# A change to a kernel

A Trainium2 kernel in raw Bass. Each change is traced through the code before it is run; then its result is given, and at the end why.

## The inputs

From the reference program:

~~~python
D_MODEL = 1024
BATCH = 1
SEQ = 128
DEPTH = 2
DEC_BATCH = 1
DEC_SEQ = 512
PAST_LEN = 128
GRID_W = 64
RMS_EPS = 1e-6
LN_EPS = 1e-5
N_MOD = 6
N_BRANCH = 3
RW_HEADS = 8
RW_HEAD_DIM = 64
RW_WIDTH = RW_HEADS * RW_HEAD_DIM
RW_LORA_W = 64
RW_LORA_A = 64
RW_LORA_G = 128
RW_GN_EPS = 64e-5
RW_SIZES = (RW_WIDTH, RW_WIDTH, RW_WIDTH, RW_LORA_W, RW_LORA_W, RW_LORA_A, RW_LORA_A, RW_LORA_G)
RW_COLS = sum(RW_SIZES)
CONV_WIDTH = 512
CONV_KERNEL = 31
ATT_HEADS = 8
ATT_KV_HEADS = 2
ATT_GROUP = ATT_HEADS // ATT_KV_HEADS
HEAD_DIM = 64
ROT_HALF = HEAD_DIM // 2
ROPE_THETA = 10000.0
Q_BLOCK = 128
PEER_HEADS = 8
PEER_N_KEYS = 128
PEER_N_EXPERTS = PEER_N_KEYS * PEER_N_KEYS
PEER_KEY_DIM = 128
PEER_HALF = PEER_KEY_DIM // 2
PEER_TOPK = 16
PEER_CHUNK = 128
IN_SIZES = (RW_COLS, 2 * CONV_WIDTH, ATT_HEADS * HEAD_DIM, ATT_KV_HEADS * HEAD_DIM, ATT_KV_HEADS * HEAD_DIM, N_BRANCH * D_MODEL)
IN_COLS = sum(IN_SIZES)
~~~

The reference program's inputs, by name, type and shape:

~~~text
x_prompt: float32 [1, 128, 1024]
x_sample: float32 [1, 512, 1024]
c: float32 [1, 1024]
cache_k: float32 [1, 2, 128, 2, 64]
cache_v: float32 [1, 2, 128, 2, 64]
state_wkv: float32 [1, 2, 2, 8, 64, 64]
c_ctx: float32 [1024]
w_mod: float32 [2, 1024, 6144]
b_mod: float32 [2, 6144]
w_in: float32 [2, 1024, 6784]
shift_mu_prev: float32 [2, 1920]
shift_mu_next: float32 [2, 1920]
rw_w0: float32 [2, 2, 512]
rw_w2: float32 [2, 2, 64, 512]
rw_a0: float32 [2, 2, 512]
rw_a2: float32 [2, 2, 64, 512]
rw_g2: float32 [2, 128, 512]
rw_k_k: float32 [2, 512]
rw_k_a: float32 [2, 512]
rw_r_k: float32 [2, 512]
rw_gn_w: float32 [2, 512]
rw_gn_b: float32 [2, 512]
w_out_rwkv: float32 [2, 512, 1024]
conv_w: float32 [2, 31, 512]
conv_b: float32 [2, 512]
conv_ln_w: float32 [2, 512]
conv_ln_b: float32 [2, 512]
w_out_conv: float32 [2, 512, 1024]
q_norm: float32 [2, 64]
k_norm: float32 [2, 64]
w_out_attn: float32 [2, 512, 1024]
w_o: float32 [2, 1024, 1024]
peer_wq: float32 [2, 1024, 1024]
peer_keys: float32 [2, 8, 2, 128, 64]
peer_u: float32 [2, 16384, 1024]
peer_v: float32 [2, 16384, 1024]
~~~

## The kernel

This version passes the check below. Parts that the changes do not touch are left out, as marked.

~~~python
from contextlib import ExitStack
import numpy as np
import concourse.bass as bass
from concourse import mybir
F32 = mybir.dt.float32
U32 = mybir.dt.uint32
ALU = mybir.AluOpType
ACT = mybir.ActivationFunctionType
AX = mybir.AxisListType.X
ds = bass.ds
P = 128
D = 1024
KD = D // P
DEPTH = 2
CTX, LAT = 128, 512
NTOK = CTX + LAT
TILES = NTOK // P
NMOD = 6
W = 512
HD = 64
HEADS = 8
PAIRS = HEADS // 2
# ... lines 23 to 30 left out
EXPERTS, KEYS, TOPK = 16384, 128, 16
# ... lines 32 to 40 left out
PROJECTED = ((COL_CONV, 512), (COL_CONV + 512, 512), (0, 512), (512, 512), (1024, 512), (COL_Q, 512), (COL_KV, 256), (COL_LORA, 384))
# ... lines 42 to 45 left out
    def __init__(self, engine, semaphore, base=0):
        self.engine, self.semaphore, self.base, self.n = engine, semaphore, base, 0
# ... lines 48 to 55 left out
class Marks:
    def __init__(self, *names):
        self.names = names
    def after(self, name, turn=0):
        return turn * len(self.names) + self.names.index(name) + 1
    def all(self, turns):
        return turns * len(self.names)
# ... lines 63 to 82 left out
def modulation_load(sp, t, s, layer, chunks, weights, bias, q):
# ... lines 84 to 89 left out
    sp.dma_start(bias[q % n][:, :], t.dram["b_mod"][layer, 0:1, c * 512:(c + 1) * 512]).then_inc(loaded[q % n], 16)
def modulation_product(nc, pe, t, s, chunks, weights, bias, q):
# ... lines 92 to 99 left out
    nc.tensor.matmul(out, t.ones[0:1, 0:2], bias[q % n][0:1, :], start=False, stop=True).then_inc(s["mod_product"], 1)
# ... lines 101 to 111 left out
def modulation_copy(nc, act, t, s, rows, q):
# ... lines 113 to 115 left out
    nc.scalar.copy(rows[q % 2][0:2, :], t.bank[4 + q % 2][0:2, :]).then_inc(s["mod_copied"], 1)
def modulation_store(nc, act, t, s, chunks, q):
    act.wait_ge(s["mod_spread"], q + 1)
    which, half = chunks[q] // 2, chunks[q] % 2
    if modulation_is_gate(chunks[q]):
        for c in range(2):
            nc.scalar.copy(t.gate_rows[:, which // 3, c, half * 512:half * 512 + 512], t.bank[6 + c]).then_inc(s["mod_stored"], 1)
    else:
        columns = t.bank[6][:, 0:8].rearrange("p (j c) -> p j c", c=2)
        target = t.mod[:, chunks[q] * 4:chunks[q] * 4 + 4, :]
        if which in (1, 4):
            nc.scalar.activation(target, columns, ACT.Identity, bias=t.ones[:, 0:1]).then_inc(s["mod_stored"], 1)
        else:
            nc.scalar.copy(target, columns).then_inc(s["mod_stored"], 1)
def modulation_stage(nc, t, s, before, layer):
    chunks = range(4)
    with ExitStack() as mem:
        weights = [mem.enter_context(nc.sbuf_tensor(f"modulation_weights{b}", [P, KD, 512], F32)) for b in range(4)]
        bias = [mem.enter_context(nc.sbuf_tensor(f"modulation_bias{b}", [1, 512], F32)) for b in range(4)]
        rows = [mem.enter_context(nc.sbuf_tensor(f"modulation_rows{b}", [2, 512], F32)) for b in range(2)]
# ... lines 136 to 167 left out
def norm_stage(nc, t, s, before, which, layer):
    with ExitStack() as mem:
        square = mem.enter_context(nc.sbuf_tensor(f"square{which}", [P, D], F32))
        total = mem.enter_context(nc.sbuf_tensor(f"square_sum{which}", [P, TILES], F32))
        root = mem.enter_context(nc.sbuf_tensor(f"rms_root{which}", [P, TILES], F32))
        inverse = mem.enter_context(nc.sbuf_tensor(f"rms_inverse{which}", [P, TILES], F32))
        normed = [mem.enter_context(nc.sbuf_tensor(f"normed{which}_{b}", [P, D], F32)) for b in range(2)]
        turned = t.bank[0:4]
# ... lines 176 to 184 left out
        if not which:
            @block.sync
            def _(sp):
                for c in range(2):
                    at, m = PROJECTED[c]
# ... lines 190 to 196 left out
        def _(act):
            for i in range(TILES):
                if i:
                    act.wait_ge(s["squared"], i)
                nc.scalar.activation(square[:, :], t.x[:, i, :], ACT.Square, accum_out=total[:, i:i + 1]).then_inc(s["squared"], 1)
            act.wait_ge(s["mean"], 1)
            nc.scalar.activation(root[:, :], total[:, :], ACT.Sqrt).then_inc(s["root"], 1)
            for i in range(TILES):
                act.wait_ge(s["turned"], 2 * i + 2)
                for k in range(4):
                    last = nc.scalar.activation(t.h[:, 4 + k, i * P:(i + 1) * P], turned[2 * (i % 2) + 1][:, k * P:(k + 1) * P],
                                                ACT.Identity, bias=t.mod[:, which * KD + 4 + k, min(i, 1):min(i, 1) + 1],
                                                scale=t.mod[:, (which + 1) * KD + 4 + k, min(i, 1):min(i, 1) + 1])
# ... lines 210 to 212 left out
        def _(pe):
            for i in range(TILES):
                pe.wait_ge(s["normed"], i + 1)
                for half in range(2):
# ... lines 217 to 221 left out
                    last.then_inc(s["turned"], 1)
        @block.vector
        def _(dve):
            dve.wait_ge(s["squared"], TILES)
            nc.vector.tensor_scalar(total[:, :], total[:, :], 1.0 / D, RMS_EPS, ALU.mult, ALU.add).then_inc(s["mean"], 1)
            dve.wait_ge(s["root"], 1)
            nc.vector.reciprocal(inverse[:, :], root[:, :]).then_inc(s["inverse"], 1)
            dve.wait_ge(s["inverse"], 1)
            def modulate(i):
                dve.wait_ge(s["turned"], 2 * i + 1)
# ... lines 232 to 236 left out
            for i in range(TILES):
                if i >= 2:
                    dve.wait_ge(s["turned"], 2 * (i - 1))
# ... lines 240 to 246 left out
def project_stage(nc, t, s, before, layer):
    BANKS = 6
    with ExitStack() as mem:
        def sbuf(name, *shape):
            return mem.enter_context(nc.sbuf_tensor("conv_" + name, [P, *shape], F32))
# ... lines 252 to 254 left out
        taps, rows = sbuf("taps", 4, TAPS), sbuf("rows", 3, 4)
        acc = sbuf("acc", 4, CONV_SPAN)
        variance, inverse = sbuf("variance", NTOK), sbuf("inverse", NTOK)
# ... lines 258 to 261 left out
        CONV_A, CONV_GATE, RKV, LORA = 0, 1, 2, 7
        chunks = PROJECTED
        units = [(c, j, g) for c in (CONV_A, CONV_GATE) for j in range(4) for g in range(2)]
# ... lines 265 to 330 left out
        def _(pe):
            def means():
                pe.wait_ge(s["convolved"], 4 * TAPS)
                for g in range(2):
                    at, m = span(g)
# ... lines 336 to 363 left out
        def _(act):
            for n in range(VECTORS, len(units)):
# ... lines 366 to 372 left out
                if n == first_lora + 5:
                    act.wait_ge(s["scaled"], 4)
# ... lines 375 to 379 left out
                if units[n][0] == CONV_GATE:
                    nc.scalar.activation(target(n), t.bank[n % BANKS][:, 0:width(n)], ACT.Sigmoid).then_inc(s["scalar_emptied"], 1)
                else:
                    nc.scalar.copy(target(n), t.bank[n % BANKS][:, 0:width(n)]).then_inc(s["scalar_emptied"], 1)
            act.wait_ge(s["scalar_emptied"], len(units) - VECTORS)
        @block.vector
        def _(dve):
            for at in (0, CTX + 1, LORA_W - 1):
                nc.vector.memset(t.lora[:, :, at:at + 1], 0.0).then_inc(s["padded"], 1)
            for at in (0, HALF_TAPS + CTX, CONV_W - HALF_TAPS):
                nc.vector.memset(t.conv_in[:, :, at:at + HALF_TAPS], 0.0).then_inc(s["padded"], 1)
# ... lines 391 to 397 left out
            for j in range(4):
                for g, (lo, m) in enumerate(GROUPS):
# ... lines 400 to 408 left out
            for g, (lo, m) in enumerate(GROUPS):
                dve.wait_ge(s["mean"], g + 1)
                at, _ = span(g)
                nc.vector.scalar_tensor_tensor(out=centred[:, :, lo:lo + m], in0=stat_bank[g][:, 0:m].unsqueeze(1).to_broadcast([P, 4, m]),
                                               scalar=-1.0 / W, in1=acc[:, :, at:at + m], op0=ALU.mult, op1=ALU.add).then_inc(s["centred"], 1)
            for g, (lo, m) in enumerate(GROUPS):
                dve.wait_ge(s["variance"], g + 1)
                nc.vector.tensor_scalar(variance[:, lo:lo + m], stat_bank[g][:, 0:m], 1.0 / W, LN_EPS, ALU.mult, ALU.add
# ... lines 417 to 419 left out
            done.step(nc.vector.reciprocal(inverse[:, :], variance[:, :]))
            done.step(nc.vector.tensor_tensor(centred[:, :, :], centred[:, :, :], inverse[:, :].unsqueeze(1).to_broadcast([P, 4, NTOK]), ALU.mult))
            for j in range(4):
                nc.vector.tensor_scalar(centred[:, j, :], centred[:, j, :], rows[:, 1, j:j + 1], rows[:, 2, j:j + 1], ALU.mult, ALU.add
                                        ).then_inc(s["scaled"], 1)
            dve.wait_ge(s["scaled"], 4)
            dve.wait_ge(s["sigmoid"], 1)
            done.step(nc.vector.tensor_tensor(t.y_conv[:, :, :], centred[:, :, :], square[:, :, :], ALU.mult))
PROJECT = ("loaded0", "loaded1", "product", "scalar_emptied", "vector_emptied", "zeroed", "zero_stored",
           "stored0", "stored1", "stored2", "stored3", "gated", "padded", "taps_loaded", "convolved", "mean", "squared", "variance",
           "centred", "with_eps", "root", "scaled", "sigmoid", "vector_steps")
def qk_stage(nc, t, s, before, layer):
    with ExitStack() as mem:
        def sbuf(name, *shape):
            return mem.enter_context(nc.sbuf_tensor("qk_" + name, [P, *shape], F32))
        square = t.inputs_ahead[:, 0:TILES * 640].rearrange("p (t n) -> p t n", t=TILES)
        total, root, inverse = (sbuf(n, TILES * 10) for n in ("total", "root", "inverse"))
        gain, rope = sbuf("gain", 640), sbuf("rope", 4, 2, HD)
        rotated = sbuf("rotated", 640)
        keys = sbuf("keys", TILES + 1, 2, P)
        block = mem.enter_context(nc.Block())
        gate_rows, gate_banks, gate_bank = t.y_rw, t.bank[6:8], t.bank[5]
# ... lines 442 to 444 left out
        def _(sp):
# ... lines 446 to 451 left out
            sp.dma_start(keys[:, TILES, 0, :], t.dram["cache_k"][layer, :, :]).then_inc(s["cache_loaded"], 16)
# ... lines 453 to 465 left out
        def _(act):
            nc.scalar.activation(square[:, :, :], t.qkv[:, :, 0:640], ACT.Square).then_inc(s["squared"], 1)
            act.wait_ge(s["vector_steps"], 2)
            nc.scalar.activation(root[:, :], total[:, :], ACT.Sqrt).then_inc(s["root"], 1)
            for b in range(2):
                act.wait_ge(s["gate_product"], b + 1)
                nc.scalar.copy(gate_rows[:, b, CTX:NTOK], gate_banks[b][:, :]).then_inc(s["gate_emptied"], 1)
            for i in range(TILES + 1):
                act.wait_ge(s["turned"], i + 1)
                nc.scalar.copy(t.keys[:, :, i * P:(i + 1) * P],
                               t.bank[i % 2][:, 0:2 * P].rearrange("p (v n) -> p v n", v=2)).then_inc(s["copied"], 1)
                if i < TILES:
                    act.wait_ge(s["q_turned"], i + 1)
                    nc.scalar.copy(t.q_turned[:, :, i * P:(i + 1) * P], t.bank[2 + i % 2].rearrange("p (j n) -> p j n", j=PAIRS)).then_inc(s["q_copied"], 1)
                if i == 0:
                    act.wait_ge(s["gate_product"], 3)
                    nc.scalar.copy(gate_rows[:, 0:2, 0:CTX], gate_bank[:, 0:2 * P].rearrange("p (b n) -> p b n", b=2)).then_inc(s["gate_emptied"], 1)
            act.wait_ge(s["copied"], TILES + 1)
# ... lines 484 to 486 left out
        def _(pe):
# ... lines 488 to 493 left out
            for b in range(2):
                lo, m = GROUPS[0]
                for k in range(KD):
                    last = nc.tensor.matmul(gate_bank[:, b * P:(b + 1) * P], t.gate_weights[:, b, k, :], t.h[:, k, lo:lo + m], start=(k == 0), stop=(k == KD - 1))
            last.then_inc(s["gate_product"], 1)
            for i in range(TILES + 1):
                pe.wait_ge(s["keys_ready"], 3 * (i + 1) if i < TILES else 3 * TILES + 2)
                if i >= 2:
                    pe.wait_ge(s["copied"], i - 1)
                for v in range(2):
                    last = nc.tensor.transpose(t.bank[i % 2][:, v * P:(v + 1) * P], keys[:, i, v, :], t.ident[:, :])
                last.then_inc(s["turned"], 1)
                if i < TILES:
                    if i >= 2:
                        pe.wait_ge(s["q_copied"], i - 1)
                    for j in range(PAIRS):
                        last = nc.tensor.transpose(t.bank[2 + i % 2][:, j * P:(j + 1) * P], t.qkv[:, i, j * P:(j + 1) * P], t.ident[:, :])
                    last.then_inc(s["q_turned"], 1)
        @block.vector
        def _(dve):
            done = Steps(dve, s["vector_steps"])
            groups = total[:, :].rearrange("p (t g) -> p t g", t=TILES)
            dve.wait_ge(s["squared"], 1)
            done.step(nc.vector.tensor_reduce(groups, square[:, :, :].rearrange("p t (g e) -> p t g e", e=HD), AX, ALU.add))
            done.step(nc.vector.tensor_scalar(total[:, :], total[:, :], 1.0 / HD, RMS_EPS, ALU.mult, ALU.add))
            dve.wait_ge(s["root"], 1)
            done.step(nc.vector.reciprocal(inverse[:, :], root[:, :]))
            all_heads = t.qkv[:, :, 0:640].rearrange("p t (g e) -> p t g e", e=HD)
            done.step(nc.vector.tensor_tensor(all_heads, all_heads, inverse[:, :].rearrange("p (t g) -> p t g", t=TILES).unsqueeze(3)
                                              .to_broadcast([P, TILES, 10, HD]), ALU.mult))
            dve.wait_ge(s["loaded"], 48)
            done.step(nc.vector.tensor_tensor(t.qkv[:, :, 0:640], t.qkv[:, :, 0:640],
                                              gain[:, :].unsqueeze(1).to_broadcast([P, TILES, 640]), ALU.mult))
            dve.wait_ge(s["cache_loaded"], 16)
            for i in range(TILES + 1):
                if 0 < i < TILES:
                    x = t.qkv[:, i, 0:640]
                    halves = x.rearrange("p (g h c e) -> p g h c e", g=10, h=2, c=2)
                    out = rotated[:, :].rearrange("p (g h c e) -> p g h c e", g=10, h=2, c=2)
                    sin = rope[:, i - 1, 1, :].rearrange("p (h c e) -> p h c e", h=2, c=2)
                    for c in range(2):
                        done.step(nc.vector.tensor_tensor(out[:, :, :, c, :], halves[:, :, :, 1 - c, :],
                                                          sin[:, :, c, :].unsqueeze(1).to_broadcast([P, 10, 2, 16]), ALU.mult))
                    done.step(nc.vector.tensor_tensor(heads(x), heads(x), rope[:, i - 1, 0, :].unsqueeze(1).to_broadcast([P, 10, HD]), ALU.mult))
                    done.step(nc.vector.tensor_tensor(x, x, rotated[:, :], ALU.add))
                if i < TILES:
                    nc.vector.tensor_copy(keys[:, i, 0, :], t.qkv[:, i, 512:640]).then_inc(s["keys_ready"], 1)
                    own = t.qkv[:, i, 512:640]
                else:
                    own = keys[:, i, 0, :]
                for v in range(2):
                    nc.vector.tensor_copy(keys[:, i, 1, v * HD:(v + 1) * HD], own[:, (1 - v) * HD:(2 - v) * HD]).then_inc(s["keys_ready"], 1)
            dve.wait_ge(s["keys_ready"], 3 * TILES + 2)
QK = ("gate_first", "gate_loaded", "gate_product", "gate_emptied", "gate_stored", "q_turned", "q_copied", "loaded", "cache_loaded", "stored", "squared", "root", "turned", "copied", "keys_ready", "vector_steps")
# ... lines 548 to 582 stand in the diff
            first = 2 * (i + 1)
            if h < 6:
                b = first + h // 3
                return [(gate_bank[:, 0:LAT], b % GATE_PLACES, k, GROUPS[1]) for k in range(KD)[h % 3 * 3:h % 3 * 3 + 3]]
            return [(gate_bank[:, (h - 6) * P:(h - 5) * P], (first + h - 6) % GATE_PLACES, k, GROUPS[0]) for k in range(KD)]
        @block.sync
        def _(sp):
            sp.dma_start(mu_lora[:, :, :], t.dram["mu_lora"][layer, :, :, :]).then_inc(s["mu_loaded"], 16)
            sp.dma_start(t.mu[:, :, :], t.dram["mu_rows"][layer, :, :].partition_broadcast(P)).then_inc(s["mu_rows_loaded"], 16)
            sp.dma_start(t.gate_weights[:, 0:2, :, :].rearrange("p b k n -> p b (k n)"),
                         t.dram["w_gate"][layer, GATE_PLACES:GATE_PLACES + 2, :, :, :].rearrange("b p k n -> p b (k n)")).then_inc(s["gate_loaded"], 16)
            for i in range(TILES):
                sp.wait_ge(s["gate_emptied"], 3 * (i + 1))
                pair, slot = i + 1, (i + 1) % 2
                sp.dma_start(t.dram["gate_scratch"][2 * pair:2 * pair + 2, :, :].rearrange("b p n -> p b n"), gate_rows[:, slot * 2:slot * 2 + 2, :]
                             ).then_inc(gate_stored[slot], 16)
            sp.wait_ge(s["mu_rows_loaded"], 16)
            sp.wait_ge(gate_stored[0], 32)
            sp.wait_ge(gate_stored[1], 48)
        @block.gpsimd
        def _(pool):
# ... lines 604 to 635 stand in the diff
                    pe.wait_ge(s["gate_emptied"], 3 * i + h // 3)
                for out, place, k, (lo, m) in gate_part(i, h):
# ... lines 638 to 668 stand in the diff
                out = t.lora_mixed[:, j, lo:lo + m]
                shifted.step(nc.vector.tensor_scalar(out, t.lora[:, j, at:at + m], mu_lora_own[:, j:j + 1], None, ALU.mult))
# ... lines 671 to 699 stand in the diff
        def _(act):
            def empty_gates(i, n):
                act.wait_ge(s["gate_product"], 3 * i + n + 1)
                if n == 0 and i >= 2:
                    act.wait_ge(gate_stored[(i + 1) % 2], 16 * (i // 2))
                slot = (i + 1) % 2 * 2
                if n < 2:
                    nc.scalar.copy(gate_rows[:, slot + n, CTX:NTOK], gate_bank[:, 0:LAT]).then_inc(s["gate_emptied"], 1)
# ... lines 708 to 730 stand in the diff
RW_BLOCKS = 12
def rwkv_inputs_stage(nc, t, s, before, layer):
    VECTOR = Marks("own", "from_prev", "from_next", "shift_sum", "z", "kk", "rk", "rk_row", "kk_sum", "kk_eps", "a0", "a1", "w0", "w1",
                   "rk_sum", "bonus", "kk_inverse", "kk_done", *[f"{n}{d}" for d in range(2) for n in ("removal", "factor", "key")])
    SCALAR = Marks("kk_square", "kk_root", "a0", "a1", "gate", "decay_sigmoid0", "decay_sigmoid1", "decay0", "decay1")
    W0, A0, K_K, K_A, R_K = 0, 2, 4, 5, 6
    with ExitStack() as mem:
        def sbuf(name, *shape):
            return mem.enter_context(nc.sbuf_tensor("rw_in_" + name, [P, *shape], F32))
        rows, mu = sbuf("rows", 7, W), t.mu
        mu_own = sbuf("mu_own", 3 * W)
        w2, a2, g2 = sbuf("w2", W), sbuf("a2", W), sbuf("g2", W)
        lora = t.lora_mixed
        cur, prev, following = sbuf("cur", 3 * W), sbuf("prev", 3 * W), sbuf("next", 3 * W)
        z = sbuf("z", 4, W)
        extra = sbuf("extra", 2, W)
        per = [sbuf(f"direction{d}", 3, W) for d in range(2)]
        square, rk, a = sbuf("square", W), sbuf("rk", W), sbuf("a", 2, W)
        total, root, inverse, dot = (sbuf(n, HEADS) for n in ("total", "root", "inverse", "dot"))
        lora_tile = sbuf("lora_tile", 3, P)
        gate_weights = [sbuf(f"gate_weights{b}", KD, P) for b in range(2)]
        gate_rows = t.y_rw
        GATES_HERE = GATE_BLOCKS - GATES_BESIDE_ATTENTION
        block = mem.enter_context(nc.Block())
        gate_loaded = (s["gate_loaded0"], s["gate_loaded1"])
        gate_stored = (s["gate_stored0"], s["gate_stored1"], s["gate_stored2"], s["gate_stored3"])
        stores = (s["z_stored"], s["extra_stored"], s["per0_stored"], s["per1_stored"])
        @block.sync
        def _(sp):
            def load(i):
                for k, buffer in enumerate((prev, cur, following)):
                    sp.dma_start(buffer[:, :], t.dram["rkv_scratch"][ds(i * CORE_ROWS + k, P), :]).then_inc(s["tile_loaded"], 16)
            def store(i):
                at = ds(i * P, P)
                sp.wait_ge(s["vector"], VECTOR.after("kk_done", i))
                sp.sem_inc(s["loads_allowed"], 1)
                sp.dma_start(t.dram["rw_scratch"][at, 0:4, :], z[:, :, :]).then_inc(stores[0], 16)
                for d in range(2):
                    sp.wait_ge(s["vector"], VECTOR.after(f"key{d}", i))
                    sp.sem_inc(s["loads_allowed"], 1)
                    sp.wait_ge(s["scalar"], SCALAR.after(f"decay{d}", i))
                    sp.sem_inc(s["loads_allowed"], 1)
                    sp.dma_start(t.dram["rw_scratch"][at, 6 + 3 * d:9 + 3 * d, :], per[d][:, :, :]).then_inc(stores[2 + d], 16)
                sp.wait_ge(s["scalar"], SCALAR.after("gate", i))
                sp.sem_inc(s["loads_allowed"], 1)
                sp.dma_start(t.dram["rw_scratch"][at, 4:6, :], extra[:, :, :]).then_inc(stores[1], 16)
# ... lines 777 to 780 left out
            with sp.Fori(1, TILES) as i:
                sp.wait_ge(s["vector"], VECTOR.after("z", i - 1))
# ... lines 783 to 807 left out
        def _(pe):
# ... lines 809 to 816 left out
            def products(i):
                pe.wait_ge(s["lora_taken"], i + 1)
                if i:
                    pe.wait_ge(s["vector"], VECTOR.after("w1", i - 1))
                    pe.wait_ge(s["scalar"], SCALAR.after("gate", i - 1))
# ... lines 822 to 839 left out
        def _(act):
# ... lines 841 to 843 left out
            def empty(b):
# ... lines 845 to 847 left out
                nc.scalar.copy(gate_rows[:, b % 4, CTX:NTOK], t.bank[5 + b % 2][:, 0:LAT])
                nc.scalar.copy(gate_rows[:, b % 4, 0:CTX], t.bank[7][:, 0:CTX]).then_inc(s["gate_emptied"], 1)
            nc.scalar.copy(lora_tile[:, :, :], lora[:, :, 0:P]).then_inc(s["lora_taken"], 1)
            for i in range(TILES):
                empty(2 * i)
                act.wait_ge(s["vector"], VECTOR.after("kk", i))
                nc.scalar.activation(square[:, :], z[:, 3, :], ACT.Square).then_inc(s["scalar"], 1)
                act.wait_ge(s["vector"], VECTOR.after("kk_eps", i))
                nc.scalar.activation(root[:, :], total[:, :], ACT.Sqrt).then_inc(s["scalar"], 1)
                if i + 1 < TILES:
                    act.wait_ge(s["products"], i + 1)
                    nc.scalar.copy(lora_tile[:, :, :], lora[:, :, (i + 1) * P:(i + 2) * P]).then_inc(s["lora_taken"], 1)
                for d in range(2):
                    act.wait_ge(s["vector"], VECTOR.after(f"a{d}", i))
# ... lines 862 to 865 left out
                nc.scalar.copy(extra[:, 1, :], t.bank[4][:, :]).then_inc(s["scalar"], 1)
                empty(2 * i + 1)
                for d in range(2):
                    act.wait_ge(s["vector"], VECTOR.after(f"w{d}", i))
                    nc.scalar.activation(per[d][:, 0, :], per[d][:, 0, :], ACT.Sigmoid).then_inc(s["scalar"], 1)
                for d in range(2):
                    act.wait_ge(s["scalar"], SCALAR.after(f"decay_sigmoid{d}", i))
# ... lines 873 to 876 left out
        def _(dve):
# ... lines 878 to 882 left out
            def spread(ap):
                return ap.unsqueeze(2).to_broadcast([P, HEADS, HD])
            def tile(i, repeated):
                done = Steps(dve, s["vector"], i * len(VECTOR.names))
# ... lines 887 to 902 left out
                dve.wait_ge(s["scalar"], SCALAR.after("kk_square", i))
                done.step(v.tensor_reduce(total[:, :], heads(square[:, :]), AX, ALU.add))
                done.step(v.tensor_scalar(total[:, :], total[:, :], KK_EPS, None, ALU.add))
# ... lines 906 to 916 left out
                dve.wait_ge(s["scalar"], SCALAR.after("kk_root", i))
                done.step(v.reciprocal(inverse[:, :], root[:, :]))
                done.step(v.tensor_tensor(heads(kk), heads(kk), spread(inverse[:, :]), ALU.mult))
                for d in range(2):
                    dve.wait_ge(s["scalar"], SCALAR.after(f"a{d}", i))
# ... lines 922 to 929 left out
def wkv_stage(nc, t, s, before, layer):
    QUADS = 2
# ... lines 932 to 934 left out
    HB = P // 2
    BLOCKS = (slice(0, HB), slice(HB, P))
    FIRST, SECOND = (BLOCKS[0], BLOCKS[1]), (BLOCKS[1], BLOCKS[0])
    with ExitStack() as mem:
        def sbuf(name, *shape):
            return mem.enter_context(nc.sbuf_tensor("wkv_" + name, [P, *shape], F32))
# ... lines 941 to 948 left out
        turned = [both(f"turned{q}", 2, 4, P) for q in range(QUADS)]
        scale = [both(f"scale{b}", PAIRS, 2) for b in range(2)]
        state, first_state, start = both("state", PAIRS, HD), both("first_state", PAIRS, HD), both("start", PAIRS, P)
        inverse = [both(f"inverse{b}", 2, 4, HB) for b in range(2)]
# ... lines 953 to 1022 left out
        def _(pe):
# ... lines 1024 to 1037 left out
            def turn(n, half, d):
                i, p = n // 2, n % 2 * 2 + half
                if half:
                    if n:
                        wait("rhs_copied", d, n)
                else:
                    wait("factored", d, i + 1)
                    wait("scale_done", d, i + 1)
                    if n > 1:
                        wait("state_done", d, n - 1)
                    elif n:
                        wait("inv_ready", d, 1)
                for j in range(4):
                    source = query[d][:, j, :] if j < 2 else key[i % 2][d][:, j - 2, :]
                    last = nc.tensor.transpose(pass_bank(d, 1 - half)[:, j * P:(j + 1) * P], source[:, p * P:(p + 1) * P], t.ident[:, :])
                last.then_inc(signal("turned", d), 1)
# ... lines 1054 to 1197 left out
        def _(act):
            def wait(name, d, n):
                act.wait_ge(signal(name, d), n)
            def exponentials(i, d):
                wait("summed", d, i + 1)
                nc.scalar.activation(query[d][:, 1, :], pass_bank(d, 0), ACT.Exp)
                nc.scalar.activation(key[i % 2][d][:, 0, :], pass_bank(d, 0), ACT.Exp, scale=-1.0).then_inc(signal("sum_read", d), 1)
                wait("before_done", d, i + 1)
                nc.scalar.activation(query[d][:, 0, :], query[d][:, 0, :], ACT.Exp).then_inc(signal("exps_done", d), 1)
# ... lines 1207 to 1210 left out
            def copy_turned(n, half, d):
                wait("turned", d, 2 * n + half + 1)
                nc.scalar.copy(turned[n % 2][d][:, half, :, :], pass_bank(d, 1 - half).rearrange("p (j n) -> p j n", j=4)).then_inc(signal("turn_copied", d), 1)
            def copy_right_side(n, d):
                wait("rhs", d, n + 1)
                nc.scalar.copy(rhs[d][:, :, :], heads(pass_bank(d, 0)[:, 0:4 * HD])).then_inc(signal("rhs_copied", d), 1)
            def copy_first(n, d):
                wait("u_first", d, n + 1)
                nc.scalar.copy(u[d][FIRST[d], :, :], heads(pass_bank(d, 0)[FIRST[d], 0:4 * HD])).then_inc(signal("u_first_copied", d), 1)
            def copy_second(n, d):
                wait("u", d, n + 1)
                nc.scalar.copy(u[d][SECOND[d], :, :], heads(pass_bank(d, 0)[SECOND[d], 0:4 * HD])).then_inc(signal("u_copied", d), 1)
            def copy_out(n, d):
# ... lines 1224 to 1226 left out
                nc.scalar.copy(out[n % 2][d][:, :], pass_bank(d, 1)[:, 0:4 * HD]).then_inc(signal("out_copied", d), 1)
# ... lines 1228 to 1254 left out
        def _(dve):
# ... lines 1256 to 1264 left out
            def factors(i, d):
                wait("exps_done", d, i + 1)
                keys = key[i % 2][d]
# ... lines 1268 to 1270 left out
                v.tensor_tensor(keys[:, 0, :], keys[:, 0, :], own[d][:, 1, :], ALU.mult).then_inc(signal("factored", d), 1)
# ... lines 1272 to 1277 left out
            def begin_inverse(n):
                for d in range(2):
                    wait("masked", d, 4 * n + 4)
                    for rows in BLOCKS:
                        v.tensor_tensor(inverse[n % 2][d][rows, 1, :, :], gram[d][n % 2][rows, :, 0, rows],
                                        block_masks[d][rows, 0, :].unsqueeze(1).to_broadcast([HB, 4, HB]), ALU.mult).then_inc(signal("paired", d), 1)
                for d in range(2):
                    wait("side", d, n + 1)
                    v.tensor_tensor(inverse[n % 2][d][:, 0, :, :], blocks(pass_bank(d, 1)[:, 0:4 * HB]),
                                    block_masks[1 - d][:, 0, :].unsqueeze(1).to_broadcast([P, 4, HB]), ALU.mult).then_inc(signal("paired", d), 1)
# ... lines 1288 to 1386 left out
def rwkv_output_stage(nc, t, s, before, layer):
    VECTOR = Marks("sum", "head_sum", "mean", "centred", "head_square", "eps", "inverse", "normed", "weighted", "biased", "bonus", "y")
    SCALAR = Marks("square", "root")
    chunks = range(4, 2 * NMOD)
    with ExitStack() as mem:
        def sbuf(name, *shape):
            return mem.enter_context(nc.sbuf_tensor("rw_out_" + name, [P, *shape], F32))
        def both(name, *shape):
            return [sbuf(f"{name}{b}", *shape) for b in range(2)]
        rows = sbuf("rows", 2, W)
        outs, extra, y = both("outs", 2, W), both("extra", 2, W), both("y", W)
        o, square = sbuf("o", W), sbuf("square", W)
        total, root, inverse = (sbuf(n, HEADS) for n in ("total", "root", "inverse"))
        gates, out_weights, product = both("gates", 2, NTOK), both("out_weights", 2, 4, P), sbuf("product", LAT)
# ... lines 1401 to 1410 left out
        def _(sp):
            def load_branch(n):
# ... lines 1413 to 1417 left out
                sp.dma_start(gates[n % 2][:, :, :], t.dram["gate_scratch"][3 * n + 1:3 * n + 3, :, :].rearrange("r p n -> p r n")).then_inc(gates_loaded[n % 2], 16)
            def load_tile(i):
                if i >= 2:
                    sp.wait_ge(s["vector"], VECTOR.after("y", i - 2))
                at = slice(i * P, (i + 1) * P)
# ... lines 1423 to 1435 left out
        def _(pe):
# ... lines 1437 to 1451 left out
            def turn(i):
                pe.wait_ge(s["vector"], VECTOR.after("y", i))
                if i:
                    pe.wait_ge(s["y_copied"], i)
                for j in range(4):
                    last = nc.tensor.transpose(turn_bank[:, j * P:(j + 1) * P], y[i % 2][:, j * P:(j + 1) * P], t.ident[:, :])
                last.then_inc(s["turned"], 1)
# ... lines 1459 to 1483 left out
        def _(dve):
# ... lines 1485 to 1488 left out
            def turn(i):
                dve.wait_ge(s["turned"], i + 1)
                v.tensor_copy(t.y_rw[:, :, i * P:(i + 1) * P], turn_bank.rearrange("p (j n) -> p j n", j=4)).then_inc(s["y_copied"], 1)
# ... lines 1492 to 1532 left out
def merge_stage(nc, t, s, before, layer):
    BANKS = 8
    FIRST = 2
    with ExitStack() as mem:
        def sbuf(name, *shape):
            return mem.enter_context(nc.sbuf_tensor("merge_" + name, [P, *shape], F32))
        gates, out_weights = sbuf("gates", KD, NTOK), sbuf("out_weights", KD, 4, P)
# ... lines 1540 to 1543 left out
        units = [(i, g) for i in range(KD) for g in range(2)]
# ... lines 1545 to 1612 left out
        self.scores, self.table_start = t.scores, t.table_start
# ... lines 1614 to 1619 left out
        self.index = [sbuf(f"index{b}", TOPK, dtype=U32) for b in range(4)]
# ... lines 1621 to 1651 left out
def peer_query_stage(nc, t, s, before):
    with ExitStack() as mem:
        queries = mem.enter_context(nc.sbuf_tensor("query_context", [P, HEADS, CTX], F32))
        scores = mem.enter_context(nc.sbuf_tensor("query_scores", [P, HEADS, 2, KEYS], F32))
        keys = t.key_rows.rearrange("p (h n) -> p h n", h=HEADS)
# ... lines 1657 to 1727 left out
def peer_stage(nc, t, s, before, layer):
# ... lines 1729 to 1731 left out
    with ExitStack() as mem:
        def sbuf(name, *shape, dtype=F32):
            return mem.enter_context(nc.sbuf_tensor("peer_" + name, [P, *shape], dtype))
# ... lines 1735 to 1737 left out
        scores, find = t.scores, t.find
        query, keys = sbuf("query", LAT), t.key_rows.rearrange("p (h n) -> p h n", h=HEADS)
        score_rows = t.score_rows.rearrange("p (i c n) -> p i c n", i=TILES - 1, c=2)
        turned_banks, query_bank, score_banks = (t.bank[5], t.bank[4]), t.bank[4], t.bank[6:8]
        total, inverse = both("total", 1), both("inverse", 1)
        top, least, index = find.top, find.least, find.index
        power, share = both("power", TOPK), both("share", TOPK)
        dots, active, weight = both("dots", TOPK), both("active", TOPK), both("weight", TOPK)
        rows = [sbuf(f"rows{k}", 2 * D) for k in range(RING)]
# ... lines 1747 to 1780 left out
            pe.sem_inc(s["mixed"], RING)
# ... lines 1782 to 1949 left out
def layer_stages(nc, t, stages, layer):
    modulation_stage(nc, t, stages["modulation"], stages["peer"], layer)
    with ExitStack() as held:
        def sbuf(stack, name, *shape):
            return stack.enter_context(nc.sbuf_tensor(name, [P, *shape], F32))
        t.y_rw, t.y_conv, t.y_attn = (sbuf(held, n, 4, NTOK) for n in ("y_rw", "y_conv", "y_attn"))
# ... lines 1956 to 1978 left out
    with ExitStack() as held:
# ... lines 1980 to 1982 left out
        t.scores = [held.enter_context(nc.sbuf_tensor(f"peer_scores{b}", [P, 2, KEYS], F32)) for b in range(2)]
        t.find = LookUp(t, lambda name, *shape, dtype=F32: held.enter_context(nc.sbuf_tensor("look_up_" + name, [P, *shape], dtype)))
# ... lines 1985 to 1987 left out
def build(nc, d):
    with ExitStack() as stack:
        t = Tensors(d)
        def sbuf(name, shape, dtype=F32):
            return stack.enter_context(nc.sbuf_tensor(name, shape, dtype))
        stages = stage_semaphores(nc, stack)
        t.psum = stack.enter_context(nc.psum_tensor("psum", [P, 8, 512], F32))
        t.bank = [t.psum[:, b, :] for b in range(8)]
        t.ident = sbuf("ident_sb", [P, P])
# ... lines 1997 to 2030 left out
        before = (row < col) if direction == 0 else (row > col)
# ... lines 2032 to 2046 left out
def rope_rows():
    inverse = (10000.0 ** (-np.arange(0, 32, 2, dtype=np.float32) / 32)).astype(np.float32)
    token = np.arange(LAT)
    out = np.zeros((LAT, 2, HD), np.float32)
    for h, place in enumerate((token // 64, token % 64)):
        angle = place[:, None].astype(np.float32) * inverse
        for c in range(2):
            at = h * 32 + c * 16
# ... lines 2055 to 2107 left out
~~~

## The check

Each version is built for the chip and then run in the instruction-level simulator with its race detector on. The run must end, and the outputs must be finite and agree with the reference within bounds. A version can fail by a data race, a semaphore race, a deadlock, NaN or inf, wrong values, a read of memory that it has not written, or a refusal by the build. The simulator fills memory that was never written with NaN and refuses most reads of bytes that still belong to an earlier tile.

## Change 1, to the kernel above

~~~diff
--- before.py
+++ after.py
@@ -548,35 +548,34 @@
 def attention_stage(nc, t, s, before, layer):
     scale = HD ** -0.5
     NK = 5 * P
-    UNITS = TILES * HEADS
-    units = [divmod(u, HEADS) for u in range(UNITS)]
-    tensor_order, vector_order, scalar_order = ["scores0", "scores1"], ["max0", "bias0", "max1", "bias1"], ["exp0"]
-    for u, (i, h) in enumerate(units):
-        ahead = u + 2 < UNITS
-        tensor_order += [f"turned{u}"] + [f"y_turned{i - 1}"] * (h == 0 and i > 0) + [f"mixed{u}"] + [f"scores{u + 2}"] * ahead
-        vector_order += [f"copied{u}"] + [f"y_copied{i - 1}"] * (h == 0 and i > 0)
-        vector_order += [f"inverse{i}", f"y{i}"] * (h == HEADS - 1) + [f"max{u + 2}", f"bias{u + 2}"] * ahead
-        scalar_order += [f"exp{u + 1}"] * (u + 1 < UNITS) + [f"copied{u}"] * (i > 0)
-    TENSOR = Marks(*tensor_order, f"y_turned{TILES - 1}")
+    ROUNDS = TILES * PAIRS
+    rounds = [divmod(r, PAIRS) for r in range(ROUNDS)]
+    bounds = [f"{what}{{0}}_{e}" for e in range(2) for what in ("max", "bias")] + [f"{what}{{0}}_{e}" for e in range(2) for what in ("inverse", "scaled")]
+    tensor_order, vector_order, scalar_order = ["scores0"], [name.format(0) for name in bounds], ["exp0_0", "exp0_1"]
+    for r, (i, p) in enumerate(rounds):
+        ahead = r + 1 < ROUNDS
+        tensor_order += [f"turned{r}_0", f"turned{r}_1"] + [f"scores{r + 1}"] * ahead + [f"mixed{r}"]
+        vector_order += [f"copied{r}_0"] + [f"y_copied{i - 1}"] * (p == 0 and i > 0) + [f"copied{r}_1"]
+        vector_order += [name.format(r + 1) for name in bounds] * ahead
+        scalar_order += [f"copied{r}_0", f"copied{r}_1"] * (i > 0) + [f"exp{r + 1}_0", f"exp{r + 1}_1"] * ahead
+    TENSOR = Marks(*tensor_order)
     VECTOR = Marks(*vector_order, f"y_copied{TILES - 1}")
     SCALAR = Marks(*scalar_order)
     GATE_HEADS = (2, 5, 7)
     with ExitStack() as mem:
         def sbuf(name, *shape):
             return mem.enter_context(nc.sbuf_tensor("attention_" + name, [P, *shape], F32))
-        largest, bias, inverse = (sbuf(n, HEADS) for n in ("largest", "bias", "inverse"))
-        total = [sbuf(f"total{b}", HEADS) for b in range(2)]
-        probs = [sbuf(f"probs{b}", NK) for b in range(2)]
-        probs_turned = [sbuf(f"probs_turned{b}", NK) for b in range(2)]
-        y = sbuf("y", W)
+        largest, bias, total, inverse = (sbuf(n, HEADS) for n in ("largest", "bias", "total", "inverse"))
+        probs = [sbuf(f"probs{e}", NK) for e in range(2)]
+        probs_turned = [sbuf(f"probs_turned{e}", NK) for e in range(2)]
         mu_lora, mu_lora_own = sbuf("mu_lora", 2, 3), sbuf("mu_lora_own", 3)
         gate_rows = t.y_rw
         block = mem.enter_context(nc.Block())
         gate_stored = (s["gate_stored0"], s["gate_stored1"])
-        LORA_UNITS = [(HEADS + 1 + 3 * n, j, g) for n, (j, g) in enumerate((j, g) for j in range(3) for g in range(2))]
-        scores_of = [t.psum[:, 2 * b:2 * b + 2, :].rearrange("p a n -> p (a n)") for b in range(2)]
-        y_bank, turned_bank, gate_bank, mixed_bank = t.bank[4], t.bank[5], t.bank[6], t.bank[7]
-        turned_last = y_bank
+        LORA_ROUNDS = [(PAIRS + 1 + 2 * n, j, g) for n, (j, g) in enumerate((j, g) for j in range(3) for g in range(2))]
+        scores_of = [t.psum[:, 2 * e:2 * e + 2, :].rearrange("p a n -> p (a n)") for e in range(2)]
+        turned_banks, gate_bank, mixed_bank = t.bank[4:6], t.bank[6], t.bank[7]
+        turned_last = [scores_of[e][:, NK + P:NK + 2 * P] for e in range(2)]
         def blocks_of(i):
             return 5 if i else 1
         def gate_part(i, h):
@@ -604,32 +603,27 @@
             clear(pool, before)
         @block.tensor
         def _(pe):
-            def scores(u):
-                i, h = units[u]
-                b = HD * (h % 2)
-                v = 0 if h // 4 == h % 2 else 1
-                out, lhs = scores_of[u % 2], t.q_turned[b:b + HD, h // 2, i * P:(i + 1) * P]
-                if i:
-                    nc.tensor.matmul(out[:, 0:512], lhs, t.keys[b:b + HD, v, P:5 * P], start=True, stop=True)
-                    last = nc.tensor.matmul(out[:, 512:640], lhs, t.keys[b:b + HD, v, 5 * P:6 * P], start=True, stop=True)
-                else:
-                    last = nc.tensor.matmul(out[:, 0:P], lhs, t.keys[b:b + HD, v, 0:P], start=True, stop=True)
+            def scores(r):
+                i, p = rounds[r]
+                if r:
+                    pe.wait_ge(s["scalar"], SCALAR.after(f"copied{r - 1}_1" if rounds[r - 1][0] else f"exp{r - 1}_1"))
+                for lo, hi in ((0, 512), (512, NK)) if i else ((0, P),):
+                    for e in range(2):
+                        rows, v = slice(e * HD, e * HD + HD), 0 if p // 2 == e else 1
+                        at = P if i else 0
+                        last = nc.tensor.matmul(scores_of[e][:, lo:hi], t.q_turned[rows, p, i * P:(i + 1) * P], t.keys[rows, v, at + lo:at + hi],
+                                                start=True, stop=True)
                 last.then_inc(s["tensor"], 1)
-            def turn_y(i):
-                pe.wait_ge(s["vector"], VECTOR.after(f"y{i}"))
-                for j in range(PAIRS):
-                    last = nc.tensor.transpose(y_bank[:, j * P:(j + 1) * P], y[:, j * P:(j + 1) * P], t.ident[:, :])
+            def turn(r, e):
+                i, _ = rounds[r]
+                pe.wait_ge(s["vector"], VECTOR.after(f"scaled{r}_{e}"))
+                for j in range(blocks_of(i)):
+                    out = turned_last[e] if j == 4 else turned_banks[e][:, j * P:(j + 1) * P]
+                    last = nc.tensor.transpose(out, probs[e][:, j * P:(j + 1) * P], t.ident[:, :])
                 last.then_inc(s["tensor"], 1)
-            scores(0)
-            scores(1)
-            for u, (i, h) in enumerate(units):
-                pe.wait_ge(s["scalar"], SCALAR.after(f"exp{u}"))
-                if i and h == 1:
-                    pe.wait_ge(s["vector"], VECTOR.after(f"y_copied{i - 1}"))
-                for j in range(blocks_of(i)):
-                    out = turned_last[:, 0:P] if j == 4 else turned_bank[:, j * P:(j + 1) * P]
-                    last = nc.tensor.transpose(out, probs[u % 2][:, j * P:(j + 1) * P], t.ident[:, :])
-                last.then_inc(s["tensor"], 1)
+            def gates(r, e):
+                i, p = rounds[r]
+                h = 2 * p + e
                 if i == TILES - 1 and h == 0:
                     pe.wait_ge(s["gate_loaded"], 16)
                 if h in (0, 3, 6):
@@ -638,31 +632,58 @@
                     last = nc.tensor.matmul(out, t.gate_weights[:, place, k, :], t.h[:, k, lo:lo + m], start=(k == 0), stop=(k == KD - 1))
                 if h in GATE_HEADS:
                     last.then_inc(s["gate_product"], 1)
+            def mix(r):
+                i, p = rounds[r]
+                at = p // 2 * HD
+                pe.wait_ge(s["vector"], VECTOR.after(f"copied{r}_1"))
                 if i:
-                    pe.wait_ge(s["scalar"], SCALAR.after(f"copied{u}"))
-                    if h == 0:
-                        turn_y(i - 1)
-                pe.wait_ge(s["vector"], VECTOR.after(f"copied{u}"))
-                at = (h // 4) * HD
+                    pe.wait_ge(s["scalar"], SCALAR.after(f"copied{r}_1"))
+                    if p == 0:
+                        pe.wait_ge(s["vector"], VECTOR.after(f"y_copied{i - 1}"))
                 for j in range(blocks_of(i)):
                     v = t.cached_v[:, at:at + HD] if j == 4 else t.qkv[:, j + (i > 0), 640 + at:640 + at + HD]
-                    last = nc.tensor.matmul(mixed_bank[:, h * HD:(h + 1) * HD], probs_turned[u % 2][:, j * P:(j + 1) * P], v,
-                                            start=(j == 0), stop=(j == blocks_of(i) - 1))
+                    for e in range(2):
+                        last = nc.tensor.matmul(mixed_bank[e * HD:e * HD + HD, p * P:(p + 1) * P], v, probs_turned[e][:, j * P:(j + 1) * P],
+                                                start=(j == 0), stop=(j == blocks_of(i) - 1))
                 last.then_inc(s["tensor"], 1)
-                if u + 2 < UNITS:
-                    scores(u + 2)
-            turn_y(TILES - 1)
+            scores(0)
+            for r in range(ROUNDS):
+                turn(r, 0)
+                turn(r, 1)
+                gates(r, 0)
+                if r + 1 < ROUNDS:
+                    scores(r + 1)
+                gates(r, 1)
+                mix(r)
         @block.vector
         def _(dve):
-            def bound(u):
-                i, h = units[u]
-                dve.wait_ge(s["tensor"], TENSOR.after(f"scores{u}"))
-                nc.vector.tensor_reduce(largest[:, h:h + 1], scores_of[u % 2][:, 0:blocks_of(i) * P], AX, ALU.max).then_inc(s["vector"], 1)
-                dve.wait_ge(s["vector"], VECTOR.after(f"max{u}"))
+            def bound(r, e):
+                i, p = rounds[r]
+                h = 2 * p + e
+                if e == 0:
+                    dve.wait_ge(s["tensor"], TENSOR.after(f"scores{r}"))
+                nc.vector.tensor_reduce(largest[:, h:h + 1], scores_of[e][:, 0:blocks_of(i) * P], AX, ALU.max).then_inc(s["vector"], 1)
+                dve.wait_ge(s["vector"], VECTOR.after(f"max{r}_{e}"))
                 nc.vector.tensor_scalar(bias[:, h:h + 1], largest[:, h:h + 1], -scale, None, ALU.mult).then_inc(s["vector"], 1)
+            def divide(r, e):
+                i, p = rounds[r]
+                h, n = 2 * p + e, blocks_of(i) * P
+                dve.wait_ge(s["scalar"], SCALAR.after(f"exp{r}_{e}"))
+                nc.vector.reciprocal(inverse[:, h:h + 1], total[:, h:h + 1]).then_inc(s["vector"], 1)
+                dve.wait_ge(s["vector"], VECTOR.after(f"inverse{r}_{e}"))
+                nc.vector.tensor_scalar(probs[e][:, 0:n], probs[e][:, 0:n], inverse[:, h:h + 1], None, ALU.mult).then_inc(s["vector"], 1)
+            def prepare(r):
+                for e in range(2):
+                    bound(r, e)
+                for e in range(2):
+                    divide(r, e)
+            def copy_turned(r, e):
+                n = 4 * P if rounds[r][0] else P
+                dve.wait_ge(s["tensor"], TENSOR.after(f"turned{r}_{e}"))
+                nc.vector.tensor_copy(probs_turned[e][:, 0:n], turned_banks[e][:, 0:n]).then_inc(s["vector"], 1)
             def copy_y(i):
-                dve.wait_ge(s["tensor"], TENSOR.after(f"y_turned{i}"))
-                nc.vector.tensor_copy(t.y_attn[:, :, i * P:(i + 1) * P], y_bank[:, :].rearrange("p (j n) -> p j n", j=PAIRS)).then_inc(s["vector"], 1)
+                dve.wait_ge(s["tensor"], TENSOR.after(f"mixed{(i + 1) * PAIRS - 1}"))
+                nc.vector.tensor_copy(t.y_attn[:, :, i * P:(i + 1) * P], mixed_bank[:, :].rearrange("p (j n) -> p j n", j=PAIRS)).then_inc(s["vector"], 1)
             shifted = Steps(dve, s["lora_shifted"])
             def shift_lora(j, g):
                 (lo, m), at = GROUPS[g], LORA_PAD[g]
@@ -671,29 +692,20 @@
                 for k, begin in enumerate((at - 1, at + 1)):
                     shifted.step(nc.vector.scalar_tensor_tensor(out=out, in0=t.lora[:, j, begin:begin + m], scalar=mu_lora[:, k, j:j + 1], in1=out,
                                                                 op0=ALU.mult, op1=ALU.add))
-            bound(0)
-            bound(1)
+            prepare(0)
             dve.wait_ge(s["mu_loaded"], 16)
             shifted.step(nc.vector.tensor_tensor(mu_lora_own[:, :], mu_lora[:, 0, :], mu_lora[:, 1, :], ALU.add))
             shifted.step(nc.vector.tensor_scalar(mu_lora_own[:, :], mu_lora_own[:, :], -1.0, 1.0, ALU.mult, ALU.add))
-            for u, (i, h) in enumerate(units):
-                for at, j, g in LORA_UNITS:
-                    if u == at:
+            for r, (i, p) in enumerate(rounds):
+                copy_turned(r, 0)
+                if i and p == 0:
+                    copy_y(i - 1)
+                copy_turned(r, 1)
+                if r + 1 < ROUNDS:
+                    prepare(r + 1)
+                for at, j, g in LORA_ROUNDS:
+                    if r == at:
                         shift_lora(j, g)
-                n = 4 * P if i else P
-                dve.wait_ge(s["tensor"], TENSOR.after(f"turned{u}"))
-                nc.vector.tensor_copy(probs_turned[u % 2][:, 0:n], turned_bank[:, 0:n]).then_inc(s["vector"], 1)
-                if i and h == 0:
-                    copy_y(i - 1)
-                if h == HEADS - 1:
-                    dve.wait_ge(s["scalar"], SCALAR.after(f"exp{u}"))
-                    nc.vector.reciprocal(inverse[:, :], total[i % 2][:, :]).then_inc(s["vector"], 1)
-                    dve.wait_ge(s["vector"], VECTOR.after(f"inverse{i}"))
-                    dve.wait_ge(s["tensor"], TENSOR.after(f"mixed{u}"))
-                    nc.vector.tensor_tensor(y[:, :].rearrange("p (h e) -> p h e", e=HD), mixed_bank[:, :].rearrange("p (h e) -> p h e", e=HD),
-                                            inverse[:, :].unsqueeze(2).to_broadcast([P, HEADS, HD]), ALU.mult).then_inc(s["vector"], 1)
-                if u + 2 < UNITS:
-                    bound(u + 2)
             copy_y(TILES - 1)
             dve.wait_ge(s["vector"], VECTOR.all(1))
         @block.scalar
@@ -708,23 +720,24 @@
                 else:
                     nc.scalar.copy(gate_rows[:, slot:slot + 2, 0:CTX], gate_bank[:, 0:2 * P].rearrange("p (b n) -> p b n", b=2)
                                    ).then_inc(s["gate_emptied"], 1)
-            def exponentials(u):
-                i, h = units[u]
-                act.wait_ge(s["vector"], VECTOR.after(f"bias{u}"))
-                n = blocks_of(i) * P
-                nc.scalar.activation(probs[u % 2][:, 0:n], scores_of[u % 2][:, 0:n], ACT.Exp, bias=bias[:, h:h + 1],
-                                     scale=scale, accum_out=total[i % 2][:, h:h + 1]).then_inc(s["scalar"], 1)
-            exponentials(0)
-            for u, (i, h) in enumerate(units):
-                if u:
-                    act.wait_ge(s["tensor"], TENSOR.after(f"turned{u - 1}"))
-                if u + 1 < UNITS:
-                    exponentials(u + 1)
-                if i:
-                    act.wait_ge(s["tensor"], TENSOR.after(f"turned{u}"))
-                    nc.scalar.copy(probs_turned[u % 2][:, 4 * P:NK], turned_last[:, 0:P]).then_inc(s["scalar"], 1)
-                if h in GATE_HEADS:
-                    empty_gates(i, GATE_HEADS.index(h))
+            def exponentials(r, e):
+                i, p = rounds[r]
+                h, n = 2 * p + e, blocks_of(i) * P
+                act.wait_ge(s["vector"], VECTOR.after(f"bias{r}_{e}"))
+                nc.scalar.activation(probs[e][:, 0:n], scores_of[e][:, 0:n], ACT.Exp, bias=bias[:, h:h + 1],
+                                     scale=scale, accum_out=total[:, h:h + 1]).then_inc(s["scalar"], 1)
+            for e in range(2):
+                exponentials(0, e)
+            for r, (i, p) in enumerate(rounds):
+                for e in range(2):
+                    if i:
+                        act.wait_ge(s["tensor"], TENSOR.after(f"turned{r}_{e}"))
+                        nc.scalar.copy(probs_turned[e][:, 4 * P:NK], turned_last[e]).then_inc(s["scalar"], 1)
+                    if e == 1 and r + 1 < ROUNDS:
+                        for ahead in range(2):
+                            exponentials(r + 1, ahead)
+                    if 2 * p + e in GATE_HEADS:
+                        empty_gates(i, GATE_HEADS.index(2 * p + e))
             act.wait_ge(s["gate_emptied"], 3 * TILES)
 ATTENTION = ("mu_loaded", "mu_rows_loaded", "lora_shifted", "tensor", "vector", "scalar", "gate_loaded", "gate_product", "gate_emptied", "gate_stored0", "gate_stored1")
 RW_R, RW_K, RW_V, RW_KK, RW_BONUS, RW_GATE, RW_DIRECTION = 0, 1, 2, 3, 4, 5, 6
~~~

### Trace

1. Hunks in order.
- Hunk 1: 40 `units` become `ROUNDS` = 20 rounds of a head pair, with new TENSOR, VECTOR and SCALAR marks. `total` is single, `y` is gone, `probs` and `probs_turned` are indexed by `e`. `turned_banks` are banks 4 and 5. `turned_last[e]` is `scores_of[e][:, 768:896]`. `LORA_ROUNDS` is new.
- Hunk 2: `scores(r)` writes both heads into banks 0-3. `turn(r, e)` waits on `scaled`. `gates(r, e)` begins.
- Hunk 3: `mix(r)` writes `mixed_bank` by partition halves. New TensorE loop. VectorE gains `divide`, `prepare`, `copy_turned`; `copy_y` reads bank 7.
- Hunk 4: new VectorE loop.
- Hunk 5: new ScalarE loop, with `empty_gates` after the exponentials.

2. Do the marks match the issue order?
- TensorE increments: scores0, then turned r_0, turned r_1, scores r+1, mixed r. This equals `tensor_order`.
- VectorE: max0_0, bias0_0, max0_1, bias0_1, inverse0_0, scaled0_0, inverse0_1, scaled0_1, then copied r_0, y_copied, copied r_1, bounds of r+1. This equals `vector_order`.
- ScalarE: copied r_0, copied r_1, exp r+1_0, exp r+1_1, as in `scalar_order`. All three agree.

3. Layout. `scores_of[e]` covers banks 2e and 2e+1, 1024 columns. Scores use 0:512 (bank 2e) and 512:640 (bank 2e+1). `turned_last[e]` at 768:896 is columns 256:384 of bank 2e+1, so ScalarE's copy reads banks 1 and 3. The two row tiles (partitions 0-63 and 64-127) write different banks: 0 and 2, then 1 and 3. The key choice `p // 2 == e` equals the old `h // 4 == h % 2` with h = 2p+e.

4. Is `scores(r+1)` ordered after the readers of banks 0-3?
- It waits on SCALAR `copied{r}_1` when i > 0, which follows both copies of `turned_last` and exp r on that queue.
- For i = 0 it waits on `exp{r}_1`.
- The max reads of round r precede `scaled{r}_e`, for which `turn` waited.
- `turn(r, 0)` writes bank 1 after `scaled{r}_0`, which follows exp r_0 and both maxima. Exp r_1 may still run, on banks 2 and 3 only. Closed.

5. Deadlock through the gates? TensorE order per round: turn, turn, `gates(r,0)` with h = 2p, scores(r+1), `gates(r,1)` with h = 2p+1, mix.
- h = 3 (p = 1, e = 1) waits for `gate_emptied` >= 3i+1. ScalarE runs `empty_gates(i, 0)` at p = 1, e = 0, after copied r_0. It needs `gate_product` from h = 2, issued in `gates(r,0)`, before scores(r+1) waits on `copied{r}_1`. Met.
- h = 6 (p = 3, e = 0) waits for 3i+2. This is the emptying for h = 5 at p = 2, e = 1, after exp r+1. Those need bias r+1, from scores(r+1), already issued. The product of h = 5 comes from `gates(r,1)` with no wait. Met.
- h = 0 waits for 3i, from h = 7 of the round before, by the same pattern.
- `mix(r)` waits on VECTOR `copied{r}_1`, which precedes `prepare(r+1)`. `copy_y(i-1)` waits on `mixed{4i-1}`, issued earlier. No cycle.

6. Banks 4 and 5. `turn(r+1, e)` overwrites them after `scaled{r+1}_e`, which VectorE issues after `copy_turned(r, e)`. The waits on `max{r+1}_e` count past those copies. Ordered.

7. `probs[e]`. Exp r+1_e overwrites what `turn(r, e)` read. It waits on `bias{r+1}_e`; VectorE waited on `scores{r+1}`, whose mark follows turned r_1. The Trainium skill, "TensorE: Matmul & The Clock Gate", states that matmuls complete in program order. The in-place scaling waits on exp and on inverse. This chain holds.

8. `probs_turned[e]`: is the overwrite in round r+1 ordered after `mix(r)` reads it? Both copies wait on `turned{r+1}_e`, which follows `mixed{r}` in TENSOR. Closed by that wait.

9. `total`, `bias`, `largest`, `inverse` at column h are rewritten four rounds later. Exp r+4 follows bias r+4, behind the reciprocal of round r. Bias r+4 follows VectorE's wait on exp r+3_1. All ordered.

10. Bank 7 reads. `copy_y(i-1)` runs in round 4i after `mixed{4i-1}`. The next writer, `mix(4i)`, waits on `y_copied{i-1}` when p == 0. The last copy waits on `mixed19`. All four column blocks and both halves are written for each tile. No overlap.

11. Accumulation in `mix`. Two groups are open in bank 7: e = 0 on partitions 0-63, e = 1 on 64-127, both with `start=(j == 0)`. Does the second start clear the first group's bits? The Trainium skill, "PSUM — Partial Sum Buffer", says the zero region is the bank times the quadrants written, and that groups in different quadrants are independent. e = 0 writes quadrants 0-1, e = 1 writes 2-3. These are column tiles, which may share a bank. Earlier p blocks lose bits but keep data and are complete. The single-shot scores in banks 1 and 3 do not accumulate.

12. Values. lhsT `v` is [128 keys, 64], rhs is [128 keys, 128 queries], so the output is [64, 128] at partition e*64 and column block p. The old transpose of `y` put feature h*64+d at block h // 2, partition (h % 2)*64+d, which is the same place. `at = p // 2 * HD` equals `(h // 4) * HD`. Normalising before the transpose uses a per-query scalar on query partitions. Key offsets for i > 0 are 128:640 and 640:768, as before.

13. Bank conflicts between VectorE and ScalarE. VectorE's max r+1_0 reads banks 0-1, then max r+1_1 reads banks 2-3, while exp r+1_0 reads banks 0-1 after bias r+1_0. Exp r+1_1 waits on bias r+1_1. ScalarE's copy from bank 1 or 3 lies between `turned{r}_e` and scores(r+1), where VectorE touches banks 4, 5 and 7 only. While ScalarE copies bank 1, TensorE's `turn(r, 1)` writes banks 5 and 3. Disjoint.

14. Remaining places. `LORA_ROUNDS` gives 5, 7, 9, 11, 13, 15, all below 20, so six shifts run. SBUF use shrinks. Removed waits belonged to `y`, `y_bank` and the old buffers, and steps 6-10 replace them. At the end, ScalarE waits for `gate_emptied` 15, past its last copy, and VectorE waits for all marks. The hand-over to the next stage stands in lines left out.

15. Weighing. No step reached a fault. The riskiest new access is the write of `scores(r+1)` into banks 1 and 3, which ScalarE reads as `turned_last`; the wait on `copied{r - 1}_1` in `scores` closes it. The interleaved groups in bank 7 come next and are kept apart by quadrant. The version should pass.

Verdict before the run: it passes the check (chance of passing: 82 in 100).

### Result

The version passed the check. It also gave the right result on a Trainium2 chip.

## Why change 1 passed

A near version failed with a data race:

~~~text
PsumBankConflict: PSUM bank conflict (core 0): PE WRITE(psum) and the earlier Activation READ(psum) both use PSUM bank 1, partitions 0-31, and nothing orders them: the earlier instruction is Activation instruction #108 and engine PE is only synchronized with Activation instructions through #107.
Prior Instruction I-2920 : ACT TensorCopy wait:S[bank0_3]>=18 out=[dt.float32@attention_probs_turned0_set+512:[[640, 128], [1, 128]]] in=[dt.float32@psum_set+768:[[4096, 128], [1, 128]]]  update:S[bank0_5]++1
[cut]
~~~

From that version to this one:

~~~diff
--- before.py
+++ after.py
@@ -607,5 +607,5 @@
                 i, p = rounds[r]
                 if r:
-                    pe.wait_ge(s["scalar"], SCALAR.after(f"exp{r - 1}_1"))
+                    pe.wait_ge(s["scalar"], SCALAR.after(f"copied{r - 1}_1" if rounds[r - 1][0] else f"exp{r - 1}_1"))
                 for lo, hi in ((0, 512), (512, NK)) if i else ((0, P),):
                     for e in range(2):
@@ -650,6 +650,6 @@
             for r in range(ROUNDS):
                 turn(r, 0)
+                turn(r, 1)
                 gates(r, 0)
-                turn(r, 1)
                 if r + 1 < ROUNDS:
                     scores(r + 1)
~~~

The change moves `turned_last[e]` to `scores_of[e][:, NK + P:NK + 2 * P]`, columns 768:896. For e = 0 that is bank 1, which `scores` also writes at 512:640. The Trainium skill, "PSUM — Partial Sum Buffer", states the rule: two engines on one bank and quadrant collide even on disjoint columns. The message applies the same rule.

The passing `scores(r)` waits on `copied{r - 1}_1` when the previous round has i > 0. That count includes both ScalarE copies out of banks 1 and 3.

The near version waited only on `exp{r - 1}_1`, which stands directly before `copied{r - 1}_0` in `scalar_order`. That wait does not reach the copy. The message agrees: PE is synchronized through #107 and the copy is #108. In the ScalarE code the gate copy of `empty_gates(0, 2)` stands between `exp4_1` and `copied4_0`, and PE reaches it through the wait on `gate_emptied` in `gates(4, 0)`. I-2920 reads `psum_set+768` into `probs_turned0` at +512 after a wait of 18. Since `scores0` is mark 1 and each round adds four, `turned{r}_0` is 2 + 4r, so 18 gives r = 4, the first round with i > 0. The write is not named in the printed part of the message, but the code fixes it: the copy waits for `turn(4, 0)`, and the next TensorE write into bank 1 is the 512:640 matmul of `scores(5)` for e = 0. The second hunk only swaps `turn(r, 1)` and `gates(r, 0)`, and neither writes bank 1.

In the kernel before the change, `turned_last` was `y_bank`, bank 4, apart from the score banks. The near version on a chip: not run.

The trace in hindsight. Step 4 decided it: it tied the write of `scores(r+1)` into banks 1 and 3 to the wait on `copied{r}_1`, using the bank arithmetic of step 3. Step 15 named that access as the riskiest, and the near version failed there. Step 5 passed over a printed wait, `gate_stored[(i + 1) % 2]` in `empty_gates` for i >= 2; the store of tile i - 2 meets it, so no cycle forms through it. Step 14 rested on left-out lines for the hand-over to the next stage, and the pass settles that for the check. The right result on the chip supports step 11 on the two groups in bank 7.

To carry over. When a change places a PSUM buffer in the spare columns of a bank that another tensor uses, convert its offsets to a bank number and check that each matmul into that bank waits on the last read of the new buffer, not only on the reads of the old tenant.
